# A change to a kernel

A Trainium2 kernel in raw Bass. Each change is traced through the code before it is run; then its result is given, and at the end why.

## The inputs

From the reference program:

~~~python
D_MODEL = 1024
BATCH = 1
SEQ = 512
DEPTH = 2
N_MIXERS = 2
MIX_WIDTH = D_MODEL
X_WIDTH = D_MODEL // 4
N_X_HEADS = 4
X_HEAD_DIM = X_WIDTH // N_X_HEADS
SEQ_MIX_WIDTH = MIX_WIDTH - X_WIDTH
LIN_HEAD_DIM = 128
N_LIN_HEADS = SEQ_MIX_WIDTH // LIN_HEAD_DIM
CONV_WIDTH = 4
CHUNK = 64
SB_HEAD_DIM = 64
N_SB_HEADS = SEQ_MIX_WIDTH // SB_HEAD_DIM
SB_BLOCK = 128
N_MEM = 256
D_FF = 4 * D_MODEL
EPS = 1e-6
N_A_LAYERS = (DEPTH + 1) // 2
N_B_LAYERS = DEPTH // 2
IN_A = 4 * SEQ_MIX_WIDTH + 2 * N_LIN_HEADS + X_WIDTH
IN_B = 3 * SEQ_MIX_WIDTH + X_WIDTH
DEPTH_2 = 1
HG_HEADS = 8
HG_DK = 128
HG_DV = D_MODEL // HG_HEADS
HG_KW = HG_HEADS * HG_DK
HG_VW = HG_HEADS * HG_DV
HG_CHUNK = 32
CONV_WIDTH_2 = D_MODEL
CONV_K = 31
IN_SIZES = (HG_KW, HG_KW, HG_VW, HG_VW, CONV_WIDTH_2, CONV_WIDTH_2, D_MODEL, D_MODEL)
IN_SPLITS = tuple(int(s) for s in np.cumsum(IN_SIZES)[:-1])
N_IN = sum(IN_SIZES)
PEER_HEADS = 8
PEER_NKEYS = 128
PEER_EXPERTS = PEER_NKEYS * PEER_NKEYS
def setup_inputs(seed=0):
    out = dict(first_inputs(seed))
    for name, value in second_inputs(seed + 1).items():
        if name != "x":
            out[name + "_2"] = value
    return out
def setup_inputs(seed=0):
    import zlib
    import numpy as np
    out = dict(_drawn_inputs(seed))
    spreads = {}
    factors = {'mem_norm': 3.521,
     'dt_bias_a': 8.0,
     'ada_b_2': 7.698,
     'norm1_g_2': 8.0,
     'lb_logits_2': 3.765,
     'hg_norm_g_2': 8.0,
     'conv_b_2': 64.0,
     'conv_ln_g_2': 64.0,
     'conv_ln_b_2': 64.0,
     'norm2_g_2': 40.023,
     'final_g_2': 7.812}
    for name, (base, spread) in spreads.items():
        noise = np.random.default_rng([zlib.crc32(name.encode()), seed]).standard_normal(out[name].shape)
        drawn = base * np.exp(spread * noise) if base else spread * noise
        out[name] = jnp.asarray(drawn.astype(out[name].dtype))
    for name, factor in factors.items():
        out[name] = (out[name] * factor).astype(out[name].dtype)
    return out
~~~

## The kernel

This version passes the check below. Parts that the changes do not touch are left out, as marked.

~~~python
from contextlib import ExitStack
import concourse.bass as bass
from concourse import mybir
F32 = mybir.dt.float32
F32R = mybir.dt.float32r
U32 = mybir.dt.uint32
ALU = mybir.AluOpType
ACT = mybir.ActivationFunctionType
AX_X = mybir.AxisListType.X
P = 128
SEQ = 512
D = 1024
DT = D // P
# ... lines 14 to 18 left out
XD = XW // XH
# ... lines 20 to 24 left out
CONV_A = 4
# ... lines 26 to 32 left out
PH = 8
NKEY = 128
TOPK = 16
HP = 2 * PH
RING = 4
UNIT_K = 8
UNIT_N = 256
# ... lines 40 to 48 left out
LAG = 3
# ... lines 50 to 55 left out
WIDE_FOUR = 48
OUT_SLOTS = 6
class Tile:
    def __init__(self, sem, n, bank, use):
        self.sem, self.n, self.bank, self.use = sem, n, bank, use
class Unit:
# ... lines 62 to 68 stand in the diff
        def sb(name, shape, dt=F32):
            return ctx.enter_context(nc.sbuf_tensor(name, shape, dt))
        def sem(name):
            return ctx.enter_context(nc.semaphore(name))
        ring = sb("weight_ring", [P, RING, UNIT_K * UNIT_N])
        X = sb("residual", [P, DT, SEQ])
        with nc.sbuf_tensor("split_normed", [P, DT, SEQ], F32R) as split_H:
            pass
        H = sb("normed", [P, DT, SEQ])
        with nc.sbuf_tensor("split_branch", [P, DT, SEQ], F32R) as split_Y:
            pass
        Y = sb("branch", [P, DT, SEQ])
        ARENA = 24960
        with nc.sbuf_tensor("split_arena", [P, ARENA], F32R) as split_arena:
            pass
        arena = sb("arena", [P, ARENA])
        ident = sb("ident", [P, P])
        ones = sb("ones", [P, P])
# ... lines 87 to 100 left out
        ada = sb("ada", [P, 6, DT])
        c_col = sb("silu_c", [P, DT])
        lb = sb("lower_bound", [P, 2, DT])
        eps = sb("eps", [P, 1])
        tok = sb("token_scalars", [P, 6, TT * LH])
        memk = sb("mem_keys", [P, DEPTH, XT, NMEM])
        memv = sb("mem_values", [P, DEPTH, 2, XW])
        sqb = sb("squares", [P, 2, SEQ])
        rstd = sb("rstd", [P, 2, SEQ])
        small6 = sb("head_scalars", [LH, 2])
        psum = [ctx.enter_context(nc.psum_tensor(f"bank{i}", [P, 512], F32)) for i in range(8)]
        voff = {}
        at = 0
# ... lines 114 to 119 left out
        def region(off, tiles, width=SEQ):
            return arena[:, off:off + tiles * width].rearrange("p (t n) -> p t n", n=width)
        landed = [sem(f"weights_landed{i}") for i in range(RING)]
        half_done = sem("half_unit_done")
        row_done = sem("row_summed")
        psum_full = sem("psum_full")
        bank_out = [sem(f"bank_read{i}") for i in range(8)]
# ... lines 127 to 131 left out
        dve_chain = sem("dve_step")
        pool_chain = sem("pool_step")
        count = {"aux": 0, "unit": 0}
        uses = [0] * 8
        units = []
        def aux(bank):
            count["aux"] += 1
# ... lines 139 to 147 stand in the diff
        def half_tile(u, half, bank):
            uses[bank] += 1
            return Tile(half_done, 2 * u.u + half + 1, bank, uses[bank])
# ... lines 151 to 164 left out
        def close_ada():
            first = ada_tiles[-1].end if ada_tiles else 0
# ... lines 167 to 169 left out
        def column_units(w, first, n, ada=False):
# ... lines 171 to 179 left out
        norms = [aux(4)]
# ... lines 181 to 211 left out
        def split_units(us, high=False):
# ... lines 213 to 233 left out
                    m["units"], m["up_tiles"], m["down_tiles"] = uu + du, ut, dt
# ... lines 235 to 265 left out
        GH = 3
# ... lines 267 to 371 left out
        hg[HH - 1]["o"] = aux(7)
        hg[HH - 1]["sum"] = aux(5)
# ... lines 374 to 405 stand in the diff
        gain_at = 84
        x_turn_at = {max(BLK_GRP * n + 46, 86): n for n in range(TT)}
# ... lines 408 to 431 left out
        A_SMALL = (6 * LH + XT) * SEQ
# ... lines 433 to 453 left out
        def split_region(off, tiles, width=SEQ):
# ... lines 455 to 464 left out
        MIX_ORDER = list(range(MT, DT)) + list(range(MT))
# ... lines 466 to 507 left out
        def wide_w(n):
            n -= wide_units[0].split
            at = F2 + 2048 * (n % 2) if n >= WIDE_FOUR or n % 4 < 2 else A2 + 3 * DT * SEQ + 2048 * (n % 2)
            return split_arena[:, at:at + 1024], split_arena[:, at + 1024:at + 2048]
        y_split = split_Y[:, :, :].rearrange("p a n -> p (a n)")
        def out_w(n):
# ... lines 514 to 516 left out
            at = A2 + 2 * DT * SEQ + 2048 * (n % 2) if n % OUT_SLOTS < 2 else F2 + 2048 * (n % 2)
            return split_arena[:, at:at + 1024], split_arena[:, at + 1024:at + 2048]
        mod_gain = sb("modulated_gain", [P, 2, DT])
        pq_f = region(0, HP)
        key_rows = [m[:, :, :, :].rearrange("p a t n -> p (a t n)").rearrange("p (i d) -> p i d", d=P) for m in (memk, memv)]
# ... lines 522 to 524 left out
        keys_t, score_s = ring[:, 2, :], ring[:, 3, :]
        work_a, work_b = [memk[:, i, :, :].rearrange("p t n -> p (t n)") for i in range(2)]
        h_tok = Y[:, :, :].rearrange("p a n -> p (a n)").rearrange("p (t d) -> p t d", d=D)
# ... lines 528 to 532 left out
        pos_u = tk[:, 3 * HP * TOPK + NE:3 * HP * TOPK + 2 * NE].bitcast(U32).rearrange("p (h k) -> p h k", k=TOPK)
        rs = rstd[:, :, :].rearrange("p a n -> p (a n)")
# ... lines 535 to 537 left out
        experts = [rs[:, (6 + i) * NE:(7 + i) * NE].bitcast(U32) for i in range(2)]
        iota16 = sb("iota16", [P, TOPK])
# ... lines 540 to 545 stand in the diff
        diag = [sb("row_diagonals", [P, GROUP, P]), level_mask[:, 0:GROUP, :]]
        gate_sum = sb("gate_sum", [P, 2, PH])
        sq_ready = sem("square_ready")
        sq_used = sem("square_summed")
        sq_total = sem("squares_added")
        rstd_ready = sem("rstd_ready")
        norm_out = sem("normed_ready")
# ... lines 553 to 612 left out
        zgb_back = sem("branch_gate_landed")
        zg_back = sem("output_gate_landed")
# ... lines 615 to 620 stand in the diff
        row_landed = [sem(f"row_landed{i}") for i in range(len(row_slots))]
        diag_ready = sem("diagonals_ready")
# ... lines 623 to 627 left out
        def full(eng, t):
            eng.wait_ge(t.sem, t.n)
        def have(eng, t):
            eng.wait_ge(bank_out[t.bank], t.use)
        def free(pe, t):
            if t.use > 1:
                pe.wait_ge(bank_out[t.bank], t.use - 1)
        class Chain:
            def __init__(self, eng, s):
                self.eng, self.s, self.n = eng, s, 0
            def mark(self, ins):
                self.n += 1
                ins.then_inc(self.s, 1)
                return self.n
            def link(self, ins):
                self.eng.wait_ge(self.s, self.mark(ins))
            def wait(self, n):
                self.eng.wait_ge(self.s, n)
# ... lines 646 to 653 left out
        def blk(ap, n):
            return ap[:, n * P:(n + 1) * P]
# ... lines 656 to 664 left out
        for name, _ in VROWS:
# ... lines 666 to 675 left out
        slot_of, held, fill = [], [], []
# ... lines 677 to 694 left out
        def _(sp):
            sp.dma_start(x_rows, a["x"].rearrange("o (t p) d -> p (o t) d", p=P)).then_inc(s_x, 16)
            sp.dma_start(mem_rows, a["mem"].rearrange("o (t p) d -> p (o t) d", p=P)).then_inc(s_mem, 16)
            def load(u):
                if u.before and u.before.split is not None:
                    sp.wait_ge(split_ready, u.before.split + 2)
                elif u.before:
                    sp.wait_ge(half_done, 2 * (u.before.u + 1))
                sp.dma_start(ring[:, u.slot, 0:u.src.shape[1] * u.cols].rearrange("p (k n) -> p k n", n=u.cols),
                             u.src).then_inc(landed[u.slot], 16)
            def load_mlp(l):
                up, down = k_major(a["w_up"][l]), k_major(a["w_down"][l])
                with sp.Fori(0, QUARTERS) as i:
                    for j, u in enumerate(mlps[l]["units"]):
                        src = (up[:, :, bass.ds(i * (4 * UNIT_N) + j * UNIT_N, UNIT_N)] if j < 4 else
# ... lines 710 to 721 left out
            sp.wait_ge(half_done, 2 * (wide_units[-1].u + 1))
            for s_ in spilled:
                sp.wait_ge(s_, 16 * (3 * DT // SPILL))
            sp.dma_start(yb_f, gates_dram[0:DT].rearrange("k p n -> p k n")).then_inc(zgb_back, 16)
            sp.dma_start(H[:, :, :], gates_dram[2 * DT:3 * DT].rearrange("k p n -> p k n")).then_inc(zg_back, 16)
            for h in range(HH):
                sp.wait_ge(h_kd, h + 1)
                sp.dma_start(zga_f[:, h, :], gates_dram[DT + h]).then_inc(zga_back, 16)
                if h % 2:
                    load(ya_units[h // 2])
            sp.wait_ge(mix_ready, LH + HH)
            for i, rows in enumerate(key_rows):
                sp.dma_start(rows, a["peer_keys_2"].rearrange("o h s n d -> n (o h s) d")[:, PH * i:PH * (i + 1), :]).then_inc(
# ... lines 735 to 741 stand in the diff
                    sp.wait_ge(out_ready, 2 * n + x + 1)
                    sp.dma_start(out[0, n * P:(n + 1) * P, 512 * x:512 * (x + 1)], h_tok[:, n, 512 * x:512 * (x + 1)]).then_inc(
                        stored, 16)
            sp.wait_ge(stored, 32 * TT)
        @block.gpsimd
        def _(pool):
# ... lines 748 to 840 left out
            for i, (u, h) in enumerate((u, h) for u in ya_units + wo_units for h in range(2)):
                t = hg[HH - 1]["o"]
                place = ((h_tail, HH // 2 * (i + 1)) if i < 2 else (bank_out[t.bank], t.use) if i < 4 else
                         (half_done, 2 * (yb_units[-1].u + 1)) if i < OUT_SLOTS else
                         (half_done, 2 * ya_units[0].u + i + 1 - OUT_SLOTS))
                split_half(u, h, out_w, ((landed[u.slot], 16 * u.load), place), u.own + h + 1)
            for r in range(NROW):
                n, c = divmod(r, NE)
                for g, (h, _) in enumerate(parts[n]):
                    if c == h * TOPK:
                        pool.wait_ge(id_ready, searched[n, g])
# ... lines 852 to 858 stand in the diff
        @block.tensor
        def _(pe):
            nrm = [0]
            def norm_sum(t, width=SEQ, sq=None):
                i = nrm[0]
                nrm[0] += 1
                free(pe, t)
                for k in range(DT):
                    pe.wait_ge(sq_ready, DT * i + k + 1)
                    m = pe.matmul(psum[t.bank][:, 0:width], ones[:], sqb[:, k % 2, 0:width] if sq is None else sq[:, k, :],
                                  start=k == 0, stop=k == DT - 1)
                    if k == DT - 1:
                        m.then_inc(psum_full, 1)
                    elif sq is None:
                        m.then_inc(sq_used, 1)
            sums = [0]
            def total_sum(t, sq):
                i = nrm[0]
                nrm[0] += 1
                sums[0] += 1
                free(pe, t)
                pe.wait_ge(sq_total, sums[0])
                pe.matmul(psum[t.bank][:], ones[:], sq[:, 0, :], start=True, stop=False)
# ... lines 882 to 888 stand in the diff
                    for h in range(2):
                        product(u, h, tiles[2 * j + h], rhs, width, ready if j == 0 and h == 0 else None)
                    modulation(u.then)
            def product(u, h, t, rhs, width=SEQ, ready=None):
# ... lines 893 to 897 left out
                m.then_inc(half_done, 1)
            def modulation(u):
# ... lines 900 to 905 left out
                pe.wait_ge(mod_sum, u.ada + 1)
# ... lines 907 to 909 left out
            pre = [0]
            def normed(k):
                pe.wait_ge(norm_out, DT * pre[0] + k + 1)
            def turn(t, parts):
                free(pe, t)
                at = 0
                for src in parts:
                    r, c = src.shape
                    m = pe.transpose(psum[t.bank][0:c, at:at + r], src, ident[0:r, 0:r])
                    at += r
                m.then_inc(psum_full, 1)
# ... lines 921 to 990 left out
                split_first(m["units"], mlp_w, m["up_tiles"][0:3], each(in_hi), each(in_lo),
                            lambda k: pe.wait_ge(in_split, IN_MLP[l] + k + 1))
# ... lines 993 to 1342 left out
            for us, tiles, hi, lo, base in ((ya_units, ya_tiles, split_H, mixed_lo, IN_MIXED),
                                            (wo_units, wo_tiles, merged_hi, merged_lo, IN_MERGED)):
                hi, lo = each(hi), each(lo)
                split_first(us, out_w, tiles[0:2], hi, lo, lambda k: pe.wait_ge(in_split, base + k + 1))
                for j, t in enumerate(tiles):
                    if j >= 2:
                        u, h = us[j // 2], j % 2
# ... lines 1350 to 1371 stand in the diff
                if i % BLK_GRP == 0:
                    for t in row_sums[n]:
                        free(pe, t)
                for j in range(GROUP):
                    r = GROUP * i + j
                    for t, c in zip(row_sums[n], (0, 512)):
# ... lines 1378 to 1423 stand in the diff
                    key_scores(*score_at[i])
                if i == gain_at:
                    for x, t in enumerate(gain_turns):
                        free(pe, t)
                        for j in range(4):
                            k = 4 * (x % 2) + j
                            col = ada[:, 5, k:k + 1] if x < 2 else vcol("final_g_2", k)
                            m = pe.matmul(blk(psum[t.bank], j), col.to_broadcast([P, P]), ident[:], start=True, stop=True)
                        m.then_inc(psum_full, 1)
# ... lines 1433 to 1437 left out
        def _(act):
            ch = Chain(act, act_chain)
            for dst, src in row_parts:
                act.dma_start(dst, src).then_inc(s_vec, 16)
            act.dma_start(small6[:, 0:1], a["dt_bias_a"].rearrange("o h -> h o")).then_inc(s_small, 16)
            act.dma_start(small6[:, 1:2], a["a_log_a"].rearrange("o h -> h o")).then_inc(s_small, 16)
            nrm = [0]
            def log_exp_table():
                act.preload_act_table_set("natural_log_exp_and_others")
            def norm_scale(t, src, ready, width=SEQ, sq=None):
                for k in range(DT):
                    ready(act, k)
                    if k >= 2 and sq is None:
                        act.wait_ge(sq_used, (DT - 1) * nrm[0] + k - 1)
                    act.activation(sqb[:, k % 2, 0:width] if sq is None else sq[:, k, :], src[:, k, :],
                                   ACT.Square).then_inc(sq_ready, 1)
                if sq is None:
                    nrm[0] += 1
                norm_factor(t, width)
            def norm_factor(t, width=SEQ, scale=1.0 / D, i=0):
                full(act, t)
                act.activation(rstd[:, i, 0:width], psum[t.bank][:, 0:width], ACT.Ln, bias=eps[:, 0:1],
                               scale=scale).then_inc(bank_out[t.bank], 1)
# ... lines 1461 to 1484 left out
            def take(t, dst, func=ACT.Copy, width=SEQ, rows=slice(0, P)):
                full(act, t)
                act.activation(dst, psum[t.bank][rows, 0:width], func).then_inc(bank_out[t.bank], 1)
# ... lines 1488 to 1783 left out
            def head_rms(h):
# ... lines 1785 to 1788 left out
                act.activation(head_rstd[h % 2], psum[t.bank][:], ACT.Ln, bias=eps[:, 0:1],
                               scale=1.0 / P).then_inc(bank_out[t.bank], 1)
# ... lines 1791 to 1795 left out
            for h in range(HH):
# ... lines 1797 to 1812 left out
                act.activation(h_eb, hb_f[:, h, :], ACT.Exp).then_inc(h_tail, 1)
# ... lines 1814 to 1820 left out
            take(hg[HH - 1]["o"], hq_f[:, HH - 1, :])
            head_square(HH - 1)
            mixed_high(HH - 2)
            head_rms(HH - 1)
            mixed_high(HH - 1)
# ... lines 1826 to 1834 stand in the diff
            def gate_exp(n, g):
                es = entries(n, g)
# ... lines 1837 to 1846 stand in the diff
                full(act, t)
                act.activation(score_s[:, 2 * P * head:2 * P * (head + heads)], psum[t.bank][:, 0:2 * P * heads],
                               ACT.Copy).then_inc(bank_out[t.bank], 1)
            def token_factor(n):
                act.wait_ge(tok_sum, 2 * n + 1)
                ch.link(act.activation(x_tok[:, 0:512], h_tok[:, n, 0:512], ACT.Square, accum_out=square_sum[:, 0:1]))
                ch.mark(act.activation(square_bias, square_sum[:, 0:1], ACT.Identity, scale=1.0 / D, bias=eps[:, 0:1]))
                act.wait_ge(tok_sum, 2 * n + 2)
# ... lines 1855 to 1880 stand in the diff
                if i in exp_after:
                    gate_exp(*exp_after[i])
                if i - LAG in score_at:
                    n, g = score_at[i - LAG]
                    head, heads = parts[n][g]
                    if n:
                        act.wait_ge(id_ready, max(searched[n - 1, x] for x, (h, _) in enumerate(parts[n - 1]) if h < head + heads))
# ... lines 1888 to 1900 left out
        def _(dve):
            ch = Chain(dve, dve_chain)
            nrm = [0]
            upd = [0]
            def take(t, dst, width=SEQ, rows=slice(0, P)):
                full(dve, t)
                dve.tensor_copy(dst, psum[t.bank][rows, 0:width]).then_inc(bank_out[t.bank], 1)
            def normalize(src, dst, gain, width=SEQ, i=0):
                nrm[0] += 1
                dve.wait_ge(rstd_ready, nrm[0])
                for k in range(DT):
                    dve.scalar_tensor_tensor(dst[:, k, :], src[:, k, :], gain(k), rstd[:, i, 0:width], ALU.mult,
                                             ALU.mult).then_inc(norm_out, 1)
            def normalize_split(gain, hi, lo, base):
                nrm[0] += 1
                dve.wait_ge(rstd_ready, nrm[0])
                for k in range(DT + 1):
                    if k < DT:
                        dve.scalar_tensor_tensor(H[:, k, :], X[:, k, :], gain(k), rstd[:, 0, :], ALU.mult,
                                                 ALU.mult).then_inc(norm_out, 1)
                    if k:
                        dve.wait_ge(in_high, base + k)
# ... lines 1923 to 1934 stand in the diff
            def squares_done(n=1):
                sq_seen[0] += DT * n
            def add_branch(gain):
                nrm[0] += 1
                dve.wait_ge(rstd_ready, nrm[0])
                marks = []
                for k in range(DT + 1):
# ... lines 1942 to 1944 left out
                    if k:
                        ch.wait(marks[k - 1])
                        dve.tensor_tensor(X[:, k - 1, :], X[:, k - 1, :], Y[:, k - 1, :], ALU.add).then_inc(x_ready, 1)
            def mixed_low(l, k):
                at = MIX_ORDER.index(k)
                dve.wait_ge(in_high, IN_OUT[l] + at + 1)
                dve.tensor_tensor(low_in[k], mixed_in[k], f32(high_in[l][k]), ALU.subtract).then_inc(in_split, 1)
            def sum_modulation(u):
                if u.layer:
                    dve.wait_ge(landed[u.slot], 16 * u.load)
# ... lines 1955 to 1966 left out
            def add_branch_split(post, pre, hi, lo, base):
                nrm[0] += 1
                dve.wait_ge(rstd_ready, nrm[0])
                marks = []
# ... lines 1971 to 2399 left out
            for k, t in enumerate(ya_tiles):
# ... lines 2401 to 2405 left out
                part = sqb[:, k % 2, :]
                dve.tensor_tensor(part, psum[t.bank][:], zga_f[:, k, :], ALU.mult).then_inc(bank_out[t.bank], 1)
                have(dve, t)
                dve.tensor_tensor(part, part, yb_f[:, k, :], ALU.add).then_inc(merged, 1)
                if k:
# ... lines 2411 to 2434 stand in the diff
            def best16(groups, val, idx, src, left):
                for lo in (0, 8):
                    cur = src if lo == 0 else left
                    for i in range(groups):
                        ch.mark(dve.max(val[:, i, lo:lo + 8], cur[:, i, :]))
# ... lines 2440 to 2442 left out
                    for i in range(groups):
                        ch.wait(m - groups + 1 + i)
# ... lines 2445 to 2447 left out
                    ch.wait(ch.n)
                    if groups > 2 and lo == 0:
                        yield
            def search(n, g):
                head, nh = parts[n][g]
                halves = slice(2 * head, 2 * (head + nh))
                heads = slice(head, head + nh)
                es = slice(head * TOPK, (head + nh) * TOPK)
                ne = nh * TOPK
                sums = work_b[:, 0:nh * TOPK * TOPK]
                have(dve, peer_scores[n][g])
                yield from best16(2 * nh, top_v[:, halves, :], top_i[:, halves, :], s3[:, halves, :], left_keys)
                ch.link(dve.tensor_copy(top_f[:, halves, :], top_i[:, halves, :]))
                pair = top_v[:, halves, :].rearrange("p (h s) k -> p h s k", s=2)
                grid = [P, nh, TOPK, TOPK]
                yield
                ch.link(dve.tensor_tensor(sums.rearrange("p (h x y) -> p h x y", x=TOPK, y=TOPK),
                                          pair[:, :, 0, :].unsqueeze(3).to_broadcast(grid),
                                          pair[:, :, 1, :].unsqueeze(2).to_broadcast(grid), ALU.add))
                yield from best16(nh, best[:, heads, :], pos_u[:, heads, :], sums.rearrange("p (h c) -> p h c", c=TOPK * TOPK),
                                  left_sums)
                yield
                pos2 = pos_u[:, heads, :].rearrange("p h k -> p (h k)")
                ids = top_f[:, halves, :].rearrange("p (h s) k -> p h s k", s=2)
                hit = sums.rearrange("p (e x) -> p e x", x=TOPK)
                hit4 = sums.rearrange("p (h k x) -> p h k x", k=TOPK, x=TOPK)
                for side, dst in ((0, e_first), (1, e_second)):
                    ch.link(dve.tensor_scalar(part_u[:, es], pos2, 4 if side == 0 else 15, None,
                                              ALU.logical_shift_right if side == 0 else ALU.bitwise_and))
                    ch.link(dve.tensor_copy(part_f[:, es], part_u[:, es]))
                    ch.link(dve.tensor_tensor(hit, bc_mid(iota16[:], ne), bc_last(part_f[:, es], TOPK), ALU.is_equal))
                    ch.link(dve.tensor_tensor(hit4, hit4, ids[:, :, side, :].unsqueeze(2).to_broadcast(grid), ALU.mult))
                    ch.link(dve.tensor_reduce(dst[:, es], hit, AX_X, ALU.add))
                    yield
                ch.link(dve.scalar_tensor_tensor(e_first[:, es], e_first[:, es], float(NKEY), e_second[:, es], ALU.mult,
                                                 ALU.add))
                dve.tensor_copy(experts[n % 2][:, es], e_first[:, es]).then_inc(id_ready, 1)
                dve.tensor_tensor(gates[n % 2][:, es].rearrange("p (h k) -> p h k", k=TOPK), best[:, heads, :],
                                  best[:, heads, 0:1].to_broadcast([P, nh, TOPK]), ALU.subtract).then_inc(soft_in, 1)
            def normalize_gates(n, g):
                head, nh = parts[n][g]
                heads = slice(head, head + nh)
# ... lines 2490 to 2494 left out
            def add_rows(n):
# ... lines 2496 to 2498 left out
                for x, t in enumerate(row_sums[n]):
                    cols = slice(512 * x, 512 * (x + 1))
                    full(dve, t)
                    dve.tensor_tensor(h_tok[:, n, cols], psum[t.bank][:], branch_gain[:, cols], ALU.mult).then_inc(
                        bank_out[t.bank], 1)
                    have(dve, t)
                    dve.tensor_tensor(h_tok[:, n, cols], h_tok[:, n, cols], x_tok[:, cols], ALU.add).then_inc(tok_sum, 1)
            def finish_rows(n):
                dve.wait_ge(tok_scale, n + 1)
                for x in range(2):
                    cols = slice(512 * x, 512 * (x + 1))
                    dve.scalar_tensor_tensor(h_tok[:, n, cols], h_tok[:, n, cols], tok_rstd, out_gain[:, cols], ALU.mult,
                                             ALU.mult).then_inc(out_ready, 1)
            def diagonals(i):
                n, c = divmod(GROUP * i, NE)
                dve.wait_ge(gelu_ready, i + 1)
                if i >= 2:
                    dve.wait_ge(row_done, GROUP * (i - 1))
# ... lines 2517 to 2525 stand in the diff
            for i in range(NGRP):
                for j in range(GROUP):
                    r = GROUP * i + j
                    row = row_slots[slot_of[r]][:, 0:D]
                    if r % NE == 0:
                        for t in tok_turns[r // NE]:
                            have(dve, t)
                    dve.wait_ge(row_landed[slot_of[r]], 16 * fill[r])
# ... lines 2534 to 2570 left out
~~~

## The check

Each version is built for the chip and then run in the instruction-level simulator with its race detector on. The run must end, and the outputs must be finite and agree with the reference within bounds. A version can fail by a data race, a semaphore race, a deadlock, NaN or inf, wrong values, a read of memory that it has not written, or a refusal by the build. The simulator fills memory that was never written with NaN and refuses most reads of bytes that still belong to an earlier tile.

## Change 1, to the kernel above

~~~diff
--- before.py
+++ after.py
@@ -62,7 +62,7 @@
     def __init__(self, u, src, cols, slot, load, before):
         self.u, self.src, self.cols = u, src, cols
         self.slot, self.load, self.before = slot, load, before
-        self.then, self.split, self.own, self.high = None, None, None, None
+        self.then, self.split, self.own, self.high, self.space = None, None, None, None, None
 def build(nc, a, out):
     ctx = ExitStack()
     with ctx:
@@ -139,9 +139,10 @@
             uses[bank] += 1
             return Tile(psum_full, count["aux"], bank, uses[bank])
         slot_units = [[] for _ in range(RING)]
-        def unit(src, cols=UNIT_N, slots=RING):
-            held = slot_units[len(units) % slots]
-            u = Unit(len(units), src, cols, len(units) % slots, len(held) + 1, held[-1] if held else None)
+        def unit(src, cols=UNIT_N, slot=None):
+            slot = len(units) % RING if slot is None else slot
+            held = slot_units[slot]
+            u = Unit(len(units), src, cols, slot, len(held) + 1, held[-1] if held else None)
             held.append(u)
             units.append(u)
             return u
@@ -374,32 +375,67 @@
         ya_units, ya_tiles = column_units(a["w_a_2"][0], 0, D // UNIT_N)
         wo_units, wo_tiles = column_units(a["w_out_2"][0], 0, D // UNIT_N)
         split_units(ya_units + wo_units)
-        norms.append(aux(4))
-        FIRST = PH // 2
-        key_turn = [aux(4 + i) for i in range(HP // 4)]
         wq = k_major(a["peer_wq_2"][0])
-        def query_units():
-            return [unit(wq[:, :, UNIT_N * j:UNIT_N * (j + 1)], slots=2) for j in range(PH)]
+        key_turn = [aux(4)]
+        last_norm = [aux(2), aux(3)]
+        def query_unit(j, slot, space=None):
+            u = (unit(wq[:, :, UNIT_N * j:UNIT_N * (j + 1)], slot=slot) if space is None else
+                 Unit(len(units), wq[:, :, UNIT_N * j:UNIT_N * (j + 1)], UNIT_N, slot, 1, None))
+            if space is not None:
+                u.space = space
+                units.append(u)
+            return u
+        def same_unit(u):
+            v = Unit(len(units), None, u.cols, u.slot, u.load, None)
+            units.append(v)
+            return v
+        def reload_unit(j, slot, before):
+            u = query_unit(j, slot)
+            u.before = before
+            return u
         parts = [[(0, 1), (1, 1)] + [(h, 2) for h in range(2, PH, 2)]] + [[(h, 2) for h in range(0, PH, 2)]] * (TT - 1)
         searched = {}
         for n in range(TT):
             for g in range(len(parts[n])):
                 searched[n, g] = len(searched) + 1
-        first_units, first_tiles = query_units(), []
+        FIRST = PH // 2
+        row_space = HP * SEQ + 6 * 2 * D
+        early_space = [arena[:, row_space + i * 2 * D:row_space + (i + 1) * 2 * D] for i in range(2)]
+        first_units, first_tiles = [], []
         tok_turns = [[] for _ in range(TT)]
         peer_scores = [[] for _ in range(TT)]
-        for j, b in enumerate((0, 1, 6, 7)):
-            first_tiles.append(half_tile(first_units[j], 1, b))
-        tok_turns[0].append(aux(2))
+        for j in range(2):
+            first_units.append(query_unit(j, j))
+        for j in range(2, FIRST):
+            first_units.append(query_unit(j, j - 2, early_space[j - 2]))
+        first_tiles.append([half_tile(first_units[0], h, h) for h in range(2)])
+        key_turn.append(aux(5))
         peer_scores[0].append(aux(4))
-        tok_turns[0].append(aux(3))
-        peer_scores[0] += [aux(5), aux(4)]
+        key_turn += [aux(6), aux(7)]
+        tok_turns[0] += [aux(2), aux(3)]
+        first_tiles.append([half_tile(first_units[1], 1, 6)])
+        first_tiles.append([half_tile(first_units[2], 1, 7)])
+        peer_scores[0].append(aux(5))
+        first_tiles.append([half_tile(first_units[3], 1, 6)])
+        peer_scores[0].append(aux(4))
+        rest_units = [None] * PH
+        rest_tiles = [None] * PH
+        def rest(j, u):
+            rest_units[j] = u
+            rest_tiles[j] = [half_tile(u, h, 7 - h) for h in range(2)]
+        for j in range(2):
+            rest(j, same_unit(first_units[j]))
         for j in range(FIRST, PH):
-            first_tiles.append(half_tile(first_units[j], 1, 2 + j % 2))
-        rest_units = query_units()
-        rest_tiles = [half_tile(u, h, 6 + h) for u in rest_units for h in range(2)]
-        first_at = {1 + 2 * y: y for y in range(2 * (PH - FIRST))}
-        query_at = {17 + 2 * y: y for y in range(2 * HP)}
+            first_units.append(reload_unit(j, j % 2, rest_units[j % 2] if j < FIRST + 2 else first_units[j - 2]))
+            first_tiles.append([half_tile(first_units[j], 1, 2 + j % 2)])
+        for j in (PH - 2, PH - 1):
+            rest(j, same_unit(first_units[j]))
+        for j in range(2, PH - 2):
+            rest(j, reload_unit(j, j % 2, rest_units[j - 2 if j >= FIRST else PH - 2 + j % 2]))
+        rest_order = [PH - 2, PH - 1] + list(range(2, PH - 2))
+        first_at = {i: y for y, i in enumerate((4, 5, 7, 8, 10, 12, 13, 15))}
+        query_at = {17 + 2 * y: (rest_order[y // 4], y % 4) for y in range(4 * len(rest_order))}
+        query_at.update({y: (1, y) for y in range(4)})
         turn_at = {20 + 4 * (2 * (n - 1) + i): (n, i) for n in range(1, TT) for i in range(2)}
         score_at = {BLK_GRP * (n - 1) + 16 * g + 35: (n, g) for n in range(1, TT) for g in range(len(parts[n]))}
         score_at.update({11: (0, 3), 19: (0, 4)})
@@ -540,6 +576,7 @@
         iota_i = sb("iota16_int", [P, TOPK], mybir.dt.int32)
         dots = sb("dots", [P, 4, GROUP])
         row_act = sb("row_gelu", [P, 4, GROUP])
+        last_rstd = Y[:, DT - 1, :]
         x_tok = memv[:, :, :, :].rearrange("p l t w -> p (l t w)")
         branch_gain, out_gain = h_flat[:, 2 * D:3 * D], h_flat[:, 3 * D:4 * D]
         square_sum, square_bias, tok_rstd = soft[:, 0, 0:2], soft[:, 1, 0:1], soft[:, 2, 0:1]
@@ -615,6 +652,9 @@
         zga_back = sem("mixer_gate_landed")
         key_ready = sem("hgrn_key_ready")
         s_keys = sem("keys_landed")
+        early_landed = [sem(f"early_query_landed{i}") for i in range(2)]
+        block_ready = sem("first_block_ready")
+        scaled_ready = sem("query_input_scaled")
         id_ready = sem("expert_ids_ready")
         soft_in = sem("gate_logits_ready")
         soft_out = sem("gate_exp_ready")
@@ -735,7 +775,12 @@
                     s_keys, 16)
             for u in wo_units:
                 load(u)
-            for u in first_units + rest_units:
+            for u in first_units[0:2]:
+                load(u)
+            sp.wait_ge(half_done, 2 * (wo_units[-1].u + 1))
+            for u, landed_early in zip(first_units[2:FIRST], early_landed):
+                sp.dma_start(u.space.rearrange("p (k n) -> p k n", n=UNIT_N), u.src).then_inc(landed_early, 16)
+            for u in first_units[FIRST:] + rest_units[2:PH - 2]:
                 load(u)
             for n in range(TT):
                 for x in range(2):
@@ -852,7 +897,9 @@
                 if held[r] is not None:
                     pool.wait_ge(row_done, held[r] + 1)
                 elif slot_of[r] >= 8:
-                    pool.wait_ge(half_done, 2 * (rest_units[-1].u + 1))
+                    pool.wait_ge(half_done, 2 * (rest_units[PH - 3].u + 1))
+                elif slot_of[r] >= 6:
+                    pool.wait_ge(half_done, 2 * (first_units[slot_of[r] - 4].u + 1))
                 pool.indirect_dma_start(row_slots[slot_of[r]], None, a["peer_uv"],
                                         bass.IndirectOffsetOnAxis(ap=experts[n % 2][:, c:c + 1], axis=0)
                                         ).then_inc(row_landed[slot_of[r]], 16)
@@ -882,7 +929,7 @@
                 pe.wait_ge(sq_ready, DT * (i + 1))
                 pe.matmul(psum[t.bank][:], ones[:], sq[:, DT - 1, :], start=False, stop=True).then_inc(psum_full, 1)
             def block_of(u, k, c, n=P):
-                return ring[:, u.slot, k * u.cols + c:k * u.cols + c + n]
+                return (ring[:, u.slot, :] if u.space is None else u.space)[:, k * u.cols + c:k * u.cols + c + n]
             def project(us, tiles, rhs, width=SEQ, ready=None):
                 for j, u in enumerate(us):
                     pe.wait_ge(landed[u.slot], 16 * u.load)
@@ -1350,22 +1397,31 @@
                         pe.wait_ge(split_ready, u.split + h + 1)
                         free(pe, t)
                         split_product(u, h, out_w, t, hi, lo)
-            total_sum(norms[4], H)
+            def keys_turn(i):
+                turn(key_turn[i], [key_rows[i // 2][:, 4 * (i % 2) + j, :] for j in range(4)])
             pe.wait_ge(s_keys, 32)
-            for i, t in enumerate(key_turn):
-                turn(t, [key_rows[i // 2][:, 4 * (i % 2) + j, :] for j in range(4)])
+            keys_turn(0)
+            sums[0] += 1
+            pe.wait_ge(sq_total, sums[0])
+            for i, (t, cols) in enumerate(zip(last_norm, (slice(0, P), slice(P, SEQ)))):
+                free(pe, t)
+                pe.matmul(psum[t.bank][:, cols], ones[:], H[:, 0, cols], start=True, stop=False)
+                pe.wait_ge(sq_ready, DT * nrm[0] + DT - 1)
+                pe.matmul(psum[t.bank][:, cols], ones[:], H[:, DT - 2, cols], start=False, stop=False)
+                pe.wait_ge(sq_ready, DT * nrm[0] + DT + i)
+                pe.matmul(psum[t.bank][:, cols], ones[:], H[:, DT - 1, cols], start=False, stop=True).then_inc(psum_full, 1)
             def key_scores(n, g):
                 t = peer_scores[n][g]
                 head, heads = parts[n][g]
                 free(pe, t)
-                for x in rest_tiles[2 * head:2 * (head + heads)] if n else first_tiles[head:head + heads]:
-                    have(pe, x)
+                for j in range(head, head + heads):
+                    for x in rest_tiles[j] if n else first_tiles[j]:
+                        have(pe, x)
+                    have(pe, key_turn[j // 2])
                 for j in range(2 * heads):
                     m = pe.matmul(blk(psum[t.bank], j), blk(pq_f[:, 2 * head + j, :], n), blk(keys_t, 2 * head + j),
                                   start=True, stop=True)
                 m.then_inc(psum_full, 1)
-            for t in key_turn:
-                have(pe, t)
             def sum_rows(i):
                 n = i // BLK_GRP
                 pe.wait_ge(diag_ready, GROUP * (i + 1))
@@ -1378,46 +1434,64 @@
                         m = pe.matmul(psum[t.bank][:], diag[i % 2][:, j, :], row_slots[slot_of[r]][:, D + c:D + c + 512],
                                       start=r % NE == 0, stop=r % NE == NE - 1)
                     m.then_inc(row_done, 1)
-            def query_piece(y):
-                x, part = divmod(y, 2)
-                u, h, t = rest_units[x // 2], x % 2, rest_tiles[x]
+            def query_piece(j, y):
+                h, part = divmod(y, 2)
+                u, t = rest_units[j], rest_tiles[j][h]
                 if part == 0:
-                    pe.wait_ge(landed[u.slot], 16 * u.load)
+                    if h == 0:
+                        pe.wait_ge(landed[u.slot], 16 * u.load)
                     free(pe, t)
                 for k in range(part * DT // 2, (part + 1) * DT // 2):
-                    if x == 0:
+                    if j == 0 and h == 0:
                         normed(k)
                     m = pe.matmul(psum[t.bank][:, P:], block_of(u, k, h * P), H[:, k, P:], start=k == 0, stop=k == DT - 1)
                 if part:
                     m.then_inc(half_done, 1)
             def first_half(j, h):
-                u, t = first_units[j], first_tiles[j]
+                u, t = first_units[j], first_tiles[j][0]
                 if h == 0:
-                    pe.wait_ge(landed[u.slot], 16 * u.load)
+                    if u.space is None:
+                        pe.wait_ge(landed[u.slot], 16 * u.load)
+                    else:
+                        pe.wait_ge(early_landed[j - 2], 16)
                     free(pe, t)
                 for k in range(DT):
-                    if j == 0 and h == 0:
-                        normed(k)
                     m = pe.matmul(blk(psum[t.bank], h), block_of(u, k, h * P), H[:, k, 0:P], start=k == 0, stop=k == DT - 1)
                 m.then_inc(half_done, 1)
+            def first_head():
+                u = first_units[0]
+                pe.wait_ge(landed[u.slot], 16 * u.load)
+                for t in first_tiles[0]:
+                    free(pe, t)
+                for k in range(DT):
+                    normed(k)
+                    for h, t in enumerate(first_tiles[0]):
+                        m = pe.matmul(blk(psum[t.bank], 0), block_of(u, k, h * P), H[:, k, 0:P], start=k == 0, stop=k == DT - 1)
+                        if k == DT - 1:
+                            m.then_inc(half_done, 1)
             def token_turn(n, x):
                 turn(tok_turns[n][x], [blk(H[:, 4 * x + j, :], n) for j in range(4)])
-            for j in range(FIRST):
+            first_head()
+            pre[0] += 1
+            keys_turn(1)
+            key_scores(0, 0)
+            for i in range(2, len(key_turn)):
+                keys_turn(i)
+            for x in range(2):
+                token_turn(0, x)
+            for j in range(1, FIRST):
                 for h in range(2):
                     first_half(j, h)
-                if j == 0:
-                    token_turn(0, 0)
-                    key_scores(0, 0)
-                    token_turn(0, 1)
-                elif j > 1:
+                if j > 1:
                     key_scores(0, j - 1)
-            pre[0] += 1
+            for y in range(4):
+                query_piece(0, y)
             for i in range(NGRP):
                 sum_rows(i)
                 if i in first_at:
                     first_half(FIRST + first_at[i] // 2, first_at[i] % 2)
                 if i in query_at:
-                    query_piece(query_at[i])
+                    query_piece(*query_at[i])
                 if i in turn_at:
                     token_turn(*turn_at[i])
                 if i in score_at:
@@ -1826,9 +1900,28 @@
             for k in range(DT):
                 act.wait_ge(merged, k + 1)
                 act.activation(merged_hi[:, k, :], sqb[:, k % 2, :], ACT.Copy).then_inc(in_high, 1)
-            norm_scale(norms[4], X, lambda eng, k: have(eng, wo_tiles[k]), sq=H)
-            for i, t in enumerate(key_turn):
-                take(t, keys_t[:, 512 * i:512 * (i + 1)])
+            first, others = slice(0, P), slice(P, SEQ)
+            for k in range(DT):
+                if k < DT - 1:
+                    have(act, wo_tiles[k])
+                    act.activation(H[:, k, :], X[:, k, :], ACT.Square).then_inc(sq_ready, 1)
+                else:
+                    act.wait_ge(block_ready, 1)
+                    act.activation(H[:, k, first], X[:, k, first], ACT.Square).then_inc(sq_ready, 1)
+            def block_factor(t, cols):
+                full(act, t)
+                act.activation(last_rstd[:, cols], psum[t.bank][:, cols], ACT.Ln, bias=eps[:, 0:1],
+                               scale=1.0 / D).then_inc(bank_out[t.bank], 1)
+                have(act, t)
+                act.activation(last_rstd[:, cols], last_rstd[:, cols], ACT.Exp, scale=-0.5).then_inc(rstd_ready, 1)
+            def shift(cols, at):
+                for k in range(DT):
+                    act.wait_ge(scaled_ready, at + k + 1)
+                    act.activation(H[:, k, cols], H[:, k, cols], ACT.Identity, bias=ada[:, 3, k:k + 1]).then_inc(norm_out, 1)
+            block_factor(last_norm[0], first)
+            have(act, wo_tiles[DT - 1])
+            act.activation(H[:, DT - 1, others], X[:, DT - 1, others], ACT.Square).then_inc(sq_ready, 1)
+            shift(first, 0)
             def entries(n, g):
                 head, heads = parts[n][g]
                 return slice(head * TOPK, (head + heads) * TOPK)
@@ -1837,10 +1930,14 @@
                 act.wait_ge(soft_in, searched[n, g])
                 act.activation(gates[n % 2][:, es], gates[n % 2][:, es], ACT.Exp).then_inc(soft_out, 1)
             def take_first(j):
-                t = first_tiles[j]
+                t = first_tiles[j][0]
                 full(act, t)
                 act.activation(pq_f[:, 2 * j:2 * j + 2, 0:P], chunks(psum[t.bank])[:, 0:2, :], ACT.Copy).then_inc(
                     bank_out[t.bank], 1)
+            def take_rest(j, h):
+                t = rest_tiles[j][h]
+                full(act, t)
+                act.activation(pq_f[:, 2 * j + h, P:], psum[t.bank][:, P:], ACT.Copy).then_inc(bank_out[t.bank], 1)
             def take_scores(n, g):
                 head, heads = parts[n][g]
                 t = peer_scores[n][g]
@@ -1855,26 +1952,31 @@
                 ch.link(act.activation(x_tok[:, 512:1024], h_tok[:, n, 512:1024], ACT.Square, accum_out=square_sum[:, 1:2]))
                 ch.link(act.activation(tok_rstd, square_sum[:, 1:2], ACT.Ln, scale=1.0 / D, bias=square_bias))
                 act.activation(tok_rstd, tok_rstd, ACT.Exp, scale=-0.5).then_inc(tok_scale, 1)
-            for j in range(FIRST):
-                take_first(j)
-                if j == 0:
-                    take(tok_turns[0][0], h_tok[:, 0, 0:512])
-                    take_scores(0, 0)
-                    take(tok_turns[0][1], h_tok[:, 0, 512:1024])
-                elif j > 1:
-                    take_scores(0, j - 1)
+            for h, t in enumerate(first_tiles[0]):
+                take(t, pq_f[:, h, 0:P], width=P)
+            take_scores(0, 0)
+            block_factor(last_norm[1], others)
+            for i in range(1, len(key_turn)):
+                take(key_turn[i], keys_t[:, 512 * i:512 * (i + 1)])
+            for x in range(2):
+                take(tok_turns[0][x], h_tok[:, 0, 512 * x:512 * (x + 1)])
+            take_first(1)
+            take_first(2)
+            take_scores(0, 1)
+            take_first(3)
+            take_scores(0, 2)
+            shift(others, DT)
             gate_exp(0, 0)
+            for h in range(2):
+                take_rest(0, h)
             gate_exp(0, 1)
             for i in range(NGRP):
                 act.wait_ge(dot_ready, GROUP * (i + 1))
                 act.activation(row_act[:, i % 4, :], dots[:, i % 4, :], ACT.Gelu).then_inc(gelu_ready, 1)
                 if i - LAG in first_at and first_at[i - LAG] % 2:
                     take_first(FIRST + first_at[i - LAG] // 2)
-                if i - LAG in query_at and query_at[i - LAG] % 2:
-                    x = query_at[i - LAG] // 2
-                    t = rest_tiles[x]
-                    full(act, t)
-                    act.activation(pq_f[:, x, P:], psum[t.bank][:, P:], ACT.Copy).then_inc(bank_out[t.bank], 1)
+                if i - LAG in query_at and query_at[i - LAG][1] % 2:
+                    take_rest(query_at[i - LAG][0], query_at[i - LAG][1] // 2)
                 if i - LAG in turn_at:
                     n, x = turn_at[i - LAG]
                     take(tok_turns[n][x], h_tok[:, n, 512 * x:512 * (x + 1)])
@@ -1923,12 +2025,12 @@
                         dve.tensor_tensor(lo[:, k - 1, :], H[:, k - 1, :], f32(hi[:, k - 1, :]), ALU.subtract).then_inc(
                             in_split, 1)
             sq_seen = [0]
-            def add_square(sq, k):
+            def add_square(sq, k, last=DT - 2):
                 if k == 0:
                     return
                 dve.wait_ge(sq_ready, sq_seen[0] + k + 1)
                 m = dve.tensor_tensor(sq[:, 0, :], sq[:, 0, :], sq[:, k, :], ALU.add)
-                if k < DT - 2:
+                if k < last:
                     ch.link(m)
                 else:
                     m.then_inc(sq_total, 1)
@@ -2411,24 +2513,23 @@
                     merged_rest(k - 1)
             merged_rest(DT - 1)
             squares_done(2)
+            first, others = slice(0, P), slice(P, SEQ)
             for k, t in enumerate(wo_tiles):
                 full(dve, t)
-                dve.scalar_tensor_tensor(X[:, k, :], psum[t.bank][:], ada[:, 2, k:k + 1], X[:, k, :], ALU.mult,
-                                         ALU.add).then_inc(bank_out[t.bank], 1)
-                if k:
-                    add_square(H, k - 1)
-            nrm[0] += 1
-            dve.wait_ge(rstd_ready, nrm[0])
-            for cols in (slice(0, P), slice(P, SEQ)):
-                marks = []
-                for k in range(DT + 1):
-                    if k < DT:
-                        marks.append(ch.mark(dve.scalar_tensor_tensor(H[:, k, cols], X[:, k, cols], mod_gain[:, 1, k:k + 1],
-                                                                      rstd[:, 0, cols], ALU.mult, ALU.mult)))
-                    if k:
-                        ch.wait(marks[k - 1])
-                        dve.tensor_scalar(H[:, k - 1, cols], H[:, k - 1, cols], ada[:, 3, k - 1:k], None,
-                                          ALU.add).then_inc(norm_out, 1)
+                for cols in (slice(0, SEQ),) if k < DT - 1 else (first, others):
+                    m = dve.scalar_tensor_tensor(X[:, k, cols], psum[t.bank][:, cols], ada[:, 2, k:k + 1], X[:, k, cols], ALU.mult,
+                                                 ALU.add)
+                    m.then_inc(block_ready if cols == first else bank_out[t.bank], 1)
+                if 1 <= k < DT - 1:
+                    add_square(H, k - 1, DT - 3)
+            take(key_turn[0], keys_t[:, 0:512])
+            def scale_input(cols):
+                nrm[0] += 1
+                dve.wait_ge(rstd_ready, nrm[0])
+                for k in range(DT):
+                    dve.scalar_tensor_tensor(H[:, k, cols], X[:, k, cols], mod_gain[:, 1, k:k + 1], last_rstd[:, cols], ALU.mult,
+                                             ALU.mult).then_inc(scaled_ready, 1)
+            scale_input(first)
             s3 = score_s.rearrange("p (i c) -> p i c", c=P)
             left_keys = work_a.rearrange("p (i c) -> p i c", c=P)
             left_sums = work_a.rearrange("p (h c) -> p h c", c=TOPK * TOPK)
@@ -2517,9 +2618,11 @@
                 for j in range(GROUP):
                     dve.tensor_scalar(diag[i % 2][:, j, :], ident[:], row_act[:, i % 4, j:j + 1],
                                       gates[n % 2][:, c + j:c + j + 1], ALU.mult, ALU.mult).then_inc(diag_ready, 1)
-            for g in range(2):
-                for _ in search(0, g):
-                    pass
+            for _ in search(0, 0):
+                pass
+            scale_input(others)
+            for _ in search(0, 1):
+                pass
             for g in range(2):
                 normalize_gates(0, g)
             walk = iter(())
~~~

### Trace

1. The diff, in order.
   - `Unit` gains `space`, and `unit()` takes `slot`.
   - The query schedule is rebuilt: `key_turn`, `last_norm` on banks 2 and 3, `same_unit`, `reload_unit`, `early_space`, and new `first_at` and `query_at`.
   - `last_rstd` is `Y[:, 7, :]`. Four semaphores are added.
   - SP loads 0 and 1 into the ring, 2 and 3 into the arena, then the reloads.
   - The pool gets waits for row slots 6 and 7.
   - PE gets a split norm, `first_head` and pieces of query 0 before the loop.
   - ACT squares in two column parts and does the shift. DVE scales by block and takes `key_turn[0]`.

2. Does `half_done` numbering match PE order? Units are created first0, 1, 2, 3, same0, same1, first4..7, same6, same7, rest2..5. PE runs `first_head`, `first_half` 1..3, then `query_piece(0, 0..3)`. In the loop, query 1 runs at i=0..3, first4..7 at 4,5,7,8,10,12,13,15, and rest 6,7,2,3,4,5 at 17..63. Each unit gives two increments in the same order, and `first_head` increments for h=0 then h=1 at k=7.

3. Does `psum_full` order match? Created: key0, norm2, norm3, key1, score(0,0), key2, key3, token0, token1, score(0,1), score(0,2). PE issues exactly that. Bank orders agree too: 4 = key0, score0, score2; 5 = key1, score1; 6 = key2, first1, first3, rest0h1; 7 = key3, first2, rest0h0; 2 and 3 = norm, token, first4..7.

4. Ring reuse. Slot 0 holds first0/same0, first4, first6/same6, rest2, rest4.
   - `before` of first4 is same0, of first6 is first4, of rest2 is rest6 and of rest4 is rest2. Slot 1 mirrors this.
   - `same_unit` does not append to `slot_units`, so load numbers follow only real DMAs, and SP issues them in that order.
   - A second wait on the same `landed` value cannot be met by the next DMA, because that load waits for `half_done` of the second use.

5. Early arena space. `row_space` = 8192 + 12288 = 20480, so the two spaces are 20480..22528 and 22528..24576, inside 24960. SP writes after `half_done` reaches 2*(wo last + 1), so the split weights and merged operands have been consumed. PE waits `early_landed[j - 2]`. The pool overwrites slot 6 after first2 and slot 7 after first3 (`slot_of - 4`). The `row_slots` line is left out, but the offset 6*2*D fits slot 6. A slot-8 gather waits `rest_units[5]`, the last executed unit.

6. Squares. ACT increments `sq_ready` nine times: k=0..6, the first block of 7, then the rest of 7. DVE calls `add_square` for 0..5 with `last` = 5: squares 1..5 go onto square 0, and k=5 increments `sq_total`. PE adds square 6 after count 7, and square 7 after counts 8 and 9 for the two banks. All eight are counted once. The base `DT * nrm[0]` is what `total_sum` used.

7. X at k=7. DVE writes `first` with `block_ready`, then `others` with `bank_out`. ACT waits `block_ready` for the first and `have(act, wo_tiles[DT - 1])` for the others. One increment per tile remains on `bank_out`.

8. Could DVE overwrite squares in H while PE reads them? `scale_input(first)` waits `rstd_ready`, which follows `psum_full` of `last_norm[0]`; that matmul read only columns 0..127. Norm 1 reads 128..511, and `scale_input(others)` waits for the second increment. ACT's late square of `H[:, 7, others]` touches other columns than the first scaling. No overlap remains.

9. ACT `shift` waits `scaled_ready` 1..8 and later 9..16, adds `ada[:, 3, k]` as a bias, and increments `norm_out`. Arithmetic is (X*gain)*rstd + shift, as before. PE's `first_head` waits eight, `pre[0]` advances, and `query_piece(0, 0..1)` waits the other eight. `Identity` already serves in `token_factor` beside `Ln` and `Exp`. In `block_factor` the `have` separates `Ln` and the in-place `Exp`; ordering is explicit.

10. `last_rstd` shares bytes with `h_tok[:, 3, 512:]` and with `split_Y`. Its write follows all wo products through `psum_full`. Token turn (3,1) is taken at i=43, after ACT has waited `scaled_ready` 16. Is it safe for `take(tok_turns[0])`? That writes `Y[:, 0:2]`, so yes.

11. Keys. DVE writes `keys_t[:, 0:512]` in ring slot 2 after `psum_full` of key 0, which follows all split products, hence the pool's reads of the ring. `have(pe, key_turn[j // 2])` covers blocks 2j and 2j+1. `search(0, 0)` overwrites `memk` through `work_a` and `work_b`: key turns 0 and 1 read `memk`, both precede `key_scores(0, 0)`, and PE matmuls complete in program order (the Trainium skill's TensorE page says so). Turns 2 and 3 read `memv`.

12. Deadlock before the loop?
    - ACT: factor 0, square, shift, two takes, score(0,0), factor 1, keys 1..3, tokens, first1, first2, score1, first3, score2, shift(others).
    - PE: norm 1 needs only the late square; token turns need banks 2 and 3 released by both factors; first1 needs key 2 out; first3 needs first1 out.
    - DVE: search(0,0) needs score(0,0), then `scale_input(others)` needs factor 1, which ACT does without waiting for it.
    - ACT's wait for `scaled_ready` 16 is met without any later ACT work. `gate_exp(0, 0)` follows an issued `soft_in`. No cycle.

13. Loop deadlines. Score (0,3) at i=11 needs first5, taken in ACT iteration 11 after its `gelu_ready`; that increment lets PE pass `sum_rows(11)`, and the take needs only first5's finished halves. Score (0,4) at 19 needs first7, taken at 18. Score (1,1) at 51 needs rest3, last part 47, taken at 50. Score (1,2) at 67 needs rest5, last part 63, taken at 66. First6 at i=10 needs bank 2 from ACT iteration 8. The H reads end at 63, before gains at 84. Each deadline is met.

14. Lines 408 to 431 and the slot schedule are left out, so any flat use of `first_tiles` there cannot be checked. No SBUF is added.

15. Nothing printed is broken. The riskiest new access is the scaling into H by column block while squares are still being summed, closed by `dve.wait_ge(rstd_ready, nrm[0])` after each block's own `psum_full`. Next is the arena weight space, closed by the pool's new `half_done` wait. The forecast is a pass.

Verdict before the run: it passes the check (chance of passing: 83 in 100).

### Result

The version passed the check. It also gave the right result on a Trainium2 chip.

## Why change 1 passed

A near version failed with a data race:

~~~text
RaceCondition: Single-core race (core 0)
WRITE(mem_keys) without proper synchronization with prior op READ(mem_keys) which is PE instruction #8179, but this WRITE is only synchronized with PE instructions through #8178.
Prior Instruction I-12132 :  PE Matmult wait:S[bank_read5]>=84 out=[dt.float32@bank5_set:[[512, 128], [1, 128]]] in=[dt.float32@ident_set:[[128, 128], [1, 128]], dt.float32@mem_keys_set+512:[[1024, 128], [1, 128]]] start_tensor_calc=True stop_tensor_calc=True is_transpose=True tile_size=(128, 128) tile_position=(0, 0) 
[cut]
~~~

From that version to this one (the hunks that bear on the fault; 3 others are left out):

~~~diff
--- before.py
+++ after.py
@@ -410,8 +410,8 @@
             first_units.append(query_unit(j, j - 2, early_space[j - 2]))
         first_tiles.append([half_tile(first_units[0], h, h) for h in range(2)])
-        tok_turns[0].append(aux(2))
+        key_turn.append(aux(5))
         peer_scores[0].append(aux(4))
-        key_turn += [aux(b) for b in (5, 6, 7)]
-        tok_turns[0].append(aux(3))
+        key_turn += [aux(6), aux(7)]
+        tok_turns[0] += [aux(2), aux(3)]
         first_tiles.append([half_tile(first_units[1], 1, 6)])
         first_tiles.append([half_tile(first_units[2], 1, 7)])
@@ -1473,9 +1474,10 @@
             first_head()
             pre[0] += 1
-            token_turn(0, 0)
+            keys_turn(1)
             key_scores(0, 0)
-            for i in range(1, len(key_turn)):
+            for i in range(2, len(key_turn)):
                 keys_turn(i)
-            token_turn(0, 1)
+            for x in range(2):
+                token_turn(0, x)
             for j in range(1, FIRST):
                 for h in range(2):
@@ -1953,10 +1955,10 @@
             for h, t in enumerate(first_tiles[0]):
                 take(t, pq_f[:, h, 0:P], width=P)
-            take(tok_turns[0][0], h_tok[:, 0, 0:512])
             take_scores(0, 0)
             block_factor(last_norm[1], others)
             for i in range(1, len(key_turn)):
                 take(key_turn[i], keys_t[:, 512 * i:512 * (i + 1)])
-            take(tok_turns[0][1], h_tok[:, 0, 512:1024])
+            for x in range(2):
+                take(tok_turns[0][x], h_tok[:, 0, 512 * x:512 * (x + 1)])
             take_first(1)
             take_first(2)
~~~

The tight place is `search(0, 0)`, which uses `mem_keys` as scratch while PE still needs its key rows. `work_a` and `work_b` are the two halves of `memk`. The message gives 1024 elements per partition, so `work_b` starts at element 512.

The near version's read is a transpose from `mem_keys_set+512` into bank 5. That is the first block of `keys_turn(1)`: `key_rows[0][:, 4, :]`. There, `keys_turn(1)` came after `key_scores(0, 0)`. DVE's `have(dve, peer_scores[n][g])` therefore covered PE only through the score matmuls, likely #8178, and the transpose was #8179. The racing write is likely the one into `sums = work_b[:, 0:nh * TOPK * TOPK]`; the message does not name it.

Here `keys_turn(1)` stands directly before `key_scores(0, 0)`, and `key_turn.append(aux(5))` comes before that score's `aux(4)`, so the `psum_full` numbers agree. PE matmuls complete in program order (the Trainium skill's TensorE page). The score's `psum_full`, ACT's `take_scores(0, 0)` and `bank_out` then carry both key turns to DVE. Turns 2 and 3 read `memv`, which this search does not write.

The trace in hindsight. The forecast was right. Step 11 decided it: key turns 0 and 1 read `memk`, both precede `key_scores(0, 0)`, and matmuls complete in order. That is exactly the order missing in the near version. Recounted: the nine `sq_ready` increments, arena bounds 20480, 22528 and 24576, query pieces at 17 to 63, and takes at 11, 18, 43, 50 and 66 all hold. Step 15 ranked the scaling into H as riskiest, while the near run points to the scratch in step 11. Step 5 rested partly on the left-out `row_slots` line, and step 14 left the lines after `x_turn_at` open; the pass settles both for the simulator, and the chip result was right too.

To carry over. When a change splits or delays an engine's compute reads of a buffer that another engine later uses as scratch, find the wait before the first scratch write and check that every such read is issued before the compute instruction of that same engine whose completion that wait covers.
